# A change to a kernel

A Trainium2 kernel in raw Bass. Each change is traced through the code before it is run; then its result is given, and at the end why.

## The inputs

From the reference program:

~~~python
D_MODEL = 1024
BATCH = 1
SEQ = 256
DEPTH = 2
GRID_W = 64
N_MIXERS = 4
GROUP_WIDTH = D_MODEL // N_MIXERS
HEAD_DIM = 64
Q_BLOCK = 128
EPS = 1e-6
NA_HEADS = GROUP_WIDTH // HEAD_DIM
NA_WIN_ROWS = 8
NA_WIN_COLS = 16
DIFF_HEADS = GROUP_WIDTH // HEAD_DIM
DIFF_QK_DIM = HEAD_DIM // 2
DIFF_V_DIM = HEAD_DIM
GQA_HEADS = GROUP_WIDTH // HEAD_DIM
GQA_KV_HEADS = GQA_HEADS // 2
ROPE_THETA = 10000.0
MLA_HEADS = GROUP_WIDTH // HEAD_DIM
MLA_Q_LORA = GROUP_WIDTH
MLA_KV_LORA = GROUP_WIDTH // 2
MLA_NOPE_DIM = HEAD_DIM
MLA_ROPE_DIM = HEAD_DIM // 2
MLA_V_DIM = HEAD_DIM
D_FF = -(-8 * D_MODEL // (3 * 256)) * 256
IN_SIZES = (
    NA_HEADS * HEAD_DIM, NA_HEADS * HEAD_DIM, NA_HEADS * HEAD_DIM,
    DIFF_HEADS * 2 * DIFF_QK_DIM, DIFF_HEADS * 2 * DIFF_QK_DIM, DIFF_HEADS * DIFF_V_DIM,
    GQA_HEADS * HEAD_DIM, GQA_KV_HEADS * HEAD_DIM, GQA_KV_HEADS * HEAD_DIM,
    MLA_Q_LORA, MLA_KV_LORA, MLA_ROPE_DIM,
)
IN_WIDTH = sum(IN_SIZES)
DEPTH_2 = 4
def setup_inputs(seed=0):
    out = dict(first_inputs(seed))
    for name, value in second_inputs(seed + 1).items():
        if name != "x":
            out[name + "_2"] = value
    return out
def setup_inputs(seed=0):
    import zlib
    import numpy as np
    out = dict(_drawn_inputs(seed))
    spreads = {}
    factors = {'diff_lambda_q2': 3.355,
     'gqa_q_norm': 6.953,
     'gqa_k_norm': 6.639,
     'mla_q_norm': 5.989,
     'mla_kv_norm': 3.4,
     'nsa_q_norm_2': 8.0,
     'nsa_k_norm_2': 8.0,
     'conv_dw_b_2': 6.227,
     'conv_ln_g_2': 4.341,
     'conv_ln_b_2': 8.0,
     'moba_q_norm_2': 8.0,
     'moba_k_norm_2': 8.0}
    for name, (base, spread) in spreads.items():
        noise = np.random.default_rng([zlib.crc32(name.encode()), seed]).standard_normal(out[name].shape)
        drawn = base * np.exp(spread * noise) if base else spread * noise
        out[name] = __import__('jax').numpy.asarray(drawn.astype(out[name].dtype))
    for name, factor in factors.items():
        out[name] = (out[name] * factor).astype(out[name].dtype)
    return out
~~~

## The kernel

This version passes the check below. Parts that the changes do not touch are left out, as marked.

~~~python
import math
from contextlib import ExitStack
import numpy as np
import concourse.bass as bass
from concourse import mybir
F32 = mybir.dt.float32
F32R = mybir.dt.float32r
I32 = mybir.dt.int32
ALU = mybir.AluOpType
ACT = mybir.ActivationFunctionType
AX_X = mybir.AxisListType.X
P = 128
S, D = 256, 1024
TT = S // P
KT = D // P
# ... lines 16 to 18 left out
W = 512
PK = 4
# ... lines 21 to 38 left out
STEP_ORDER = (4, 12, 5, 13, 6, 7, 14, 8, 9, 15, 10, 11, 0, 1, 2, 3, 16, 17, 18, 19)
TURN_LAG = 3
NA_LAST, DF_LAST, GQ_LAST = (max(STEP_ORDER.index(i) for i in range(a, b)) for a, b in ((0, 4), (4, 12), (12, 16)))
NA_FIRST, ML_FIRST = (min(STEP_ORDER.index(i) for i in range(a, a + 4)) for a in (0, 16))
# ... lines 43 to 48 stand in the diff
LAGS = 8
PADDED = S + TAPS + 2
SHIFTED = S + 4 * (LAGS - 1)
LAYERS = [("A", 0), ("A", 1), ("nsa", 0), ("sb", 1), ("conv", 2), ("moba", 3)]
# ... lines 53 to 60 left out
def constant_tables():
# ... lines 62 to 65 left out
    both = {"ident": np.eye(P), "ones": np.ones((P, P))}
# ... lines 67 to 83 left out
        "before": tiles(np.where(t[:, None] < t[None, :], 0.0, NEG))[:, np.r_[0:S, S + P:2 * S]],
# ... lines 85 to 92 left out
    at, where = 0, {}
# ... lines 94 to 101 left out
        self.before = -1
# ... lines 103 to 113 left out
        p.before = self.holder.get(p.slot, -1)
# ... lines 115 to 119 left out
class Phase:
    def __init__(self, kind, counts=None, chunks=None, out=None, gain=None, layer=None, post=None,
                 row=None, l=None, uq=None, ukv=None, cmp=None, variant=None,
                 first=None, n=None, per=None, ups=None, downs=None, kt=None):
        self.kind, self.counts = kind, counts or {}
        self.chunks, self.out, self.gain, self.layer, self.post = chunks, out, gain, layer, post
# ... lines 126 to 130 left out
        self.before = None
        self.row, self.l, self.uq, self.ukv, self.cmp = row, l, uq, ukv, cmp
        self.variant, self.first, self.n, self.per, self.ups, self.downs, self.kt = variant, first, n, per, ups, downs, kt
def add_gemm(plan, w, k_rows, width, out, order=None, between=None, cuts=None):
    chunks = []
    kt_all = k_rows // P
    if cuts is None:
        cuts = [(n0, min(W, width - n0)) for n0 in (range(0, width, W) if order is None else [W * c for c in order])]
    for n0, n in cuts:
        pieces = []
        for k0 in range(0, kt_all, PK):
            kt = min(PK, kt_all - k0)
            pieces.append((plan.add([(0, kt, n, ("rows", w, k0, n0))]), k0, kt))
        chunks.append((n0, n, pieces))
        if between and len(chunks) - 1 in between:
            between[len(chunks) - 1]()
    ph = Phase("gemm", chunks=chunks, out=out)
    if out == "proj":
        ph.counts = {"evac_a": len(chunks), "evac_d": len(chunks)}
# ... lines 150 to 156 stand in the diff
def make_plan(A):
    plan, phases = Plan(), []
    def norm(gain_col, layer, post=None):
        phases.append(Phase("norm", gain=gain_col, layer=layer, post=post,
                            counts={"ss_ready": TT, "rstd_ready": 1, "hT_tr": KT // 2, "hT_hi": KT, "hT_lo": KT}))
# ... lines 162 to 164 left out
    def mix_counts(base):
        c = dict(base)
        c.update({"hT_hi": KT, "hT_lo": KT})
        return c
    for index, (kind, l) in enumerate(LAYERS):
        if kind == "A":
# ... lines 171 to 179 left out
            c.update({"prep": 1, "lat_sq": 4, "gq_root": 1, "gq_prep": 1, "ml_prep": 1, "lat_a": 2, "lat_d": 2,
                      "na_flip": 1, "na_ready": NA_H, "aux_tr": 2, "aux_hi": 3, "aux_lo": 3,
                      "lam_ready": 1, "lam_exp": 1, "hT_tr": 1, "kcat_a": 2, "od_ready": 1, "od_taken": 2})
            phases.append(Phase("mixA", l=l, uq=uq, ukv=ukv, counts=c))
# ... lines 184 to 193 left out
            def up(c):
                for k0 in (0, PK):
                    plan.add([(0, PK, CH_A, ("rows", gu, k0, c * CH_A)),
                              (PK * CH_A, PK, CH_A, ("rows", gu, k0, FF_A + c * CH_A))], ring=3)
# ... lines 198 to 200 left out
                plan.add([(0, 2, D, ("rows", down, 2 * (c - 1), 0))], ring=3)
            plan.add([(0, 2, D, ("rows", down, 2 * (n - 1), 0))], ring=3)
            plan.align()
# ... lines 204 to 210 stand in the diff
            if kind == "conv":
                phases.append(add_gemm(plan, A["conv_w_in_2"][0], D, width, "gated", (2, 0, 3, 1)))
            elif kind == "nsa":
# ... lines 214 to 219 left out
                g1.counts["tab_ready"] = 1
            else:
                g1 = add_gemm(plan, A[kind + "_w_in_2"][0], D, width, "proj")
                g1.counts["tab_ready"] = 1 if kind == "moba" else 0
            if kind != "conv":
                phases.append(g1)
            if kind == "nsa":
# ... lines 227 to 230 left out
                phases.append(Phase("nsa", cmp=cmp_pieces, counts=c))
                g1.mix = phases[-1]
            elif kind == "sb":
                c = mix_counts({name: H2 for name in ("s_ready", "sb_z", "sb_n", "sb_exp", "sb_log", "sb_sp", "sb_sum",
                                                      "sb_diff", "sb_prob", "pt_ready", "pt_evac", "o_done")})
                phases.append(Phase("sb", counts=c))
                g1.mix = phases[-1]
            elif kind == "conv":
# ... lines 239 to 241 left out
                phases.append(Phase("conv", counts=c))
            else:
                c = mix_counts(units(8, 8, 8))
                c.update({"prep": 4, "heads_sq": 4, "heads_root": 2, "heads_scaled": 4})
                phases.append(Phase("moba", counts=c))
# ... lines 247 to 254 left out
            def up_b(c):
                for k0 in (0, PK):
                    plan.add([(0, PK, W, ("rows", w_up, k0, c * CH_B))])
            def down_b(c):
                for n0 in (0, W):
                    plan.add([(0, PK, W, ("rows", w_down, PK * c, n0))])
# ... lines 261 to 263 left out
                down_b(c - 1)
            down_b(n - 1)
            phases.append(Phase("ffn", variant="B", first=first, n=n, per=4, ups=2, downs=2, kt=PK,
                                counts={"half_kept": 2 * n, "r_ready": 2 * n, "r2_ready": 2 * n, "act_hi": 2 * n, "act_lo": 2 * n, "x_written": 2 * TT}))
# ... lines 268 to 273 stand in the diff
class Tally:
    def __init__(self):
        self.n = {}
    def __getitem__(self, name):
        return self.n.get(name, 0)
    def advance(self, phase):
        for name, k in phase.counts.items():
# ... lines 281 to 294 left out
SEMS = ["x_landed", "const_landed", "second_landed", "vec_landed", "vec_later_landed", "row_landed", "na_landed", "post_landed",
        "out_stored", "hi_ready", "lo_ready", "piece_used", "x_written", "ss_ready", "rstd_ready", "tile_done", "y_sq", "hT_tr", "hT_hi",
        "hT_lo", "evac_a", "evac_d", "s_ready", "s_max", "p_exp", "p_norm", "pt_ready", "pt_evac", "o_done",
# ... lines 298 to 301 left out
def first_second_block(nc, A, out, conv_rows, where_both, where_first, where_second):
    plan, phases = make_plan(A)
    with ExitStack() as ctx:
# ... lines 305 to 308 left out
        sem = {name: ctx.enter_context(nc.semaphore(name)) for name in SEMS}
# ... lines 310 to 317 left out
        hT_hi, hT_lo = hT[:, :, 0, :], hT[:, :, 1, :]
# ... lines 319 to 324 left out
        both = sb("both", [P, where_both["ones"][1]])
# ... lines 326 to 352 left out
        c_rec = small[:, 202:218]
        acc = ps("acc", [P, 4, W])
        tr = ps("tr", [P, 2, W])
# ... lines 356 to 361 stand in the diff
            return (up, acc)[i][:, t, :]
        def flip_bank(j):
            return (tr, up)[j // 2][:, j % 2, :]
# ... lines 365 to 374 left out
        ident = cb("ident")
# ... lines 376 to 592 left out
        def _(sp):
            def load(ps_, i=None):
                p0 = ps_[0]
                if p0.before >= 0:
                    sp.wait_ge(sem["lo_ready"], along(i, ps_, lambda p: p.before + 1))
                for j, (at, kt, n, (what, w, *where)) in enumerate(p0.parts):
                    if what == "taps":
                        src = w[where[0]:where[0] + 16].rearrange("l p n -> p l n")
                    else:
                        k0 = along(i, ps_, lambda p: p.parts[j][3][2])
# ... lines 603 to 605 left out
                    sp.dma_start(piece_view(raw, p0.slot, at, kt, n), src).then_inc(raw_landed[p0.slot], 16)
            sp.dma_start(both[:, :], A["both"]).then_inc(sem["const_landed"], 16)
            sp.dma_start(x[:, :, :], A["x"][0].rearrange("(t p) d -> p t d", p=P)).then_inc(sem["x_landed"], 16)
            def load_rows(vectors, landed):
                for r0, dst, name in vectors:
                    v = A[name].rearrange("l (k c) -> (l k) c", c=P)
                    sp.dma_start(dst[r0:r0 + v.shape[0], :], v).then_inc(sem[landed], 16)
# ... lines 613 to 615 left out
            def load_later_vectors():
# ... lines 617 to 619 left out
                sp.dma_start(vec_rows[1][24:88, :], pos).then_inc(sem["vec_later_landed"], 16)
                taps = A["conv_dw_w_2"][0].rearrange("j (k c) -> (j k) c", c=P)
                for half in range(2):
                    rows_here = VEC_ROWS[2 + half]
                    sp.dma_start(vec_rows[2 + half][0:rows_here, :], taps[P * half:P * half + rows_here, :])\
                      .then_inc(sem["vec_later_landed"], 16)
            def load_first():
                sp.dma_start(region[:, 2048:2048 + n_first], A["first"]).then_inc(sem["row_landed"], 16)
            def load_layer_rows(l):
                for dst, src in rows[ROWS_PER_LAYER * l:ROWS_PER_LAYER * (l + 1)]:
                    sp.dma_start(dst, src).then_inc(sem["row_landed"], 16)
# ... lines 631 to 637 stand in the diff
                beside.update({begins + SLOTS: lambda: load_layer_rows(1), begins + SLOTS + 1: load_second_bias})
            def load_fixed(at):
                load([plan.pieces[at]])
# ... lines 641 to 643 left out
            for ph in phases:
                if ph.kind == "ffn":
# ... lines 646 to 651 left out
                    with sp.Fori(0, ph.n - 2) as i:
# ... lines 653 to 662 left out
            sp.wait_ge(sem["x_written"], total["x_written"] - TT)
            sp.dma_start(rows_view[:, :, 0:W], x[:, :, 0:W]).then_inc(sem["out_stored"], 16)
            for t in range(TT):
                sp.wait_ge(sem["x_written"], total["x_written"] - 1 + t)
                sp.dma_start(rows_view[:, t, W:D], x[:, t, W:D]).then_inc(sem["out_stored"], 16)
            sp.wait_ge(sem["out_stored"], 16 * (1 + TT))
        @block.gpsimd
        def _(pool):
# ... lines 671 to 728 left out
            def rows_out(k0, u):
                pool.dma_start(rows_of(k0, u.shape[1]), u).then_inc(sem["rows_out"], 16)
# ... lines 731 to 775 left out
        def _(act):
# ... lines 777 to 783 left out
            def split_hi(ps_, i=None):
                p0 = ps_[0]
                act.wait_ge(raw_landed[p0.slot], along(i, ps_, lambda p: p.landed))
                if p0.before >= 0:
                    act.wait_ge(sem["piece_used"], along(i, ps_, lambda p: p.before + 1))
                nc.scalar.activation(w_hi[:, p0.slot, 0:p0.floats], raw[:, p0.slot, 0:p0.floats], ACT.Copy)\
                    .then_inc(sem["hi_ready"], 1)
            def split_next(k=2):
                for _ in range(k):
                    if split_at[0] < len(plan.pieces):
                        split_hi([plan.pieces[split_at[0]]])
# ... lines 795 to 804 stand in the diff
                if n["x_written"]:
                    act.wait_ge(sem["x_written"], n["x_written"])
                for t in range(TT):
                    nc.scalar.activation(h[:, t, :], x[:, t, :], ACT.Square, accum_out=ss[:, t:t + 1])\
# ... lines 809 to 811 left out
            def y_square(bank, t, b, scale=float(D) ** -0.5):
                nc.scalar.activation(proj[:, t, W * b:W * b + W], bank, ACT.Square,
                                     scale=scale, accum_out=ss[:, 2 + 2 * t + b:3 + 2 * t + b]).then_inc(sem["y_sq"], 1)
            def gemm(ph):
                for i, (n0, w, pieces) in enumerate(ph.chunks):
                    if ph.mix is not None and (ph.mix.kind, i) == ("nsa", 5):
                        nsa_ahead(ph.mix)
                    else:
                        split_next(1 if i == 0 and ph.out == "proj" and ph.opens.before == "y" else 2)
# ... lines 821 to 826 left out
                    if ph.out == "y":
                        act.wait_ge(sem["tile_done"], n["tile_done"] + i + 1)
# ... lines 829 to 860 left out
            def rows_padded(j, base):
                act.wait_ge(sem["pt_ready"], base + j + 1)
                nc.scalar.activation(padded_rows(j), pairs(tr[:, j % 2, :]), ACT.Copy).then_inc(sem["pt_evac"], 1)
            def gated(ph, i, n0, w, pieces):
                if i == 0:
                    act.wait_ge(sem["tap_tr"], n["tap_tr"] + 1)
                    taps = up[:, 0, 0:4 * LAGS * KT].rearrange("p (q j k) -> p q j k", q=4, j=LAGS)
                    nc.scalar.activation(lag_taps, taps[:, :, :, 0:CONV_PE], ACT.Copy).then_inc(sem["tap_evac"], 1)
# ... lines 869 to 882 left out
            def vectors_out(slabs, turned):
                act.wait_ge(sem["vec_tr"], turned)
# ... lines 885 to 888 left out
            def evac_job(j, dst, scale, base):
                act.wait_ge(sem["pt_ready"], base + j + 1)
                src = tr[0:dst.shape[0], j % 2, 0:dst.shape[1] * S].rearrange("p (a s) -> p a s", s=S)
                nc.scalar.activation(dst, src, ACT.Copy, scale=scale).then_inc(sem["pt_evac"], 1)
# ... lines 893 to 906 left out
            def nsa_job(jj, j):
                act.wait_ge(sem["pt_ready"], n["pt_ready"] + jj + 1)
                src = tr[:, jj % 2, :].rearrange("p (a s) -> p a s", s=S)
                nc.scalar.activation(jobs_for("nsa")[j][1], src, ACT.Copy).then_inc(sem["pt_evac"], 1)
            def cmp_hi(ph, b):
# ... lines 912 to 914 left out
                nc.scalar.activation(aux_hi[:, 0:960], x_tap, ACT.Copy).then_inc(sem["aux_hi"], 1)
# ... lines 916 to 919 left out
            def cmp_raw(ph, b):
                act.wait_ge(sem["piece_used"], ph.cmp[b][1] + 1)
                nc.scalar.activation(c_raw[b], up[0:30, b, 0:HD2], ACT.Copy).then_inc(sem["cmp_raw"], 1)
# ... lines 923 to 944 left out
            def A_1(ph):
                if ph.l == 0:
                    vectors_out((1, 2, 3), 2)
                for k in range(3):
                    act.wait_ge(sem["aux_tr"], n["aux_tr"] + (1 if k < 2 else 2))
                    g = 96 + 2 * ph.l + k if k < 2 else 100 + ph.l
                    nc.scalar.activation(aux_hi[:, S * k:S * k + S], tr[:, k // 2, S * (k % 2):S * (k % 2) + S],
                                         ACT.Copy, scale=gain_col[:, g:g + 1]).then_inc(sem["aux_hi"], 1)
            def A_2(ph):
                split_next(1)
                act.wait_ge(sem["piece_used"], ph.uq + 1)
                nc.scalar.activation(proj[:, 0, 2048:2432], up[:, 0, 0:384], ACT.Copy).then_inc(sem["lat_a"], 1)
                act.wait_ge(sem["piece_used"], ph.ukv + 1)
                nc.scalar.activation(proj[:, 0, A_IN:A_IN + W], tr[:, 0, :], ACT.Copy).then_inc(sem["lat_a"], 1)
            def A_3(ph):
                act.wait_ge(sem["lat_a"], n["lat_a"] + 2)
                act.wait_ge(sem["lat_d"], n["lat_d"] + 2)
                for t in range(TT):
                    kv = proj[:, t, A_IN:A_IN + W].rearrange("p (h c) -> p h c", h=ML_H)
                    nc.scalar.activation(kcat[:, t, :, 0:HD], kv[:, :, 0:HD], ACT.Copy).then_inc(sem["kcat_a"], 1)
# ... lines 965 to 1002 left out
            def mix_out_hi(ks, n_o):
                act.wait_ge(sem["o_done"], n["o_done"] + n_o)
                for k in ks:
                    nc.scalar.activation(hT_hi[:, k, :], accT[:, k, :], ACT.Copy).then_inc(sem["hT_hi"], 1)
# ... lines 1007 to 1014 left out
            def mix_A(ph):
                def pair_out_hi(ks):
                    for k in ks:
                        nc.scalar.activation(hT_hi[:, k, :], accT[:, O_PLACE[k], :], ACT.Copy).then_inc(sem["hT_hi"], 1)
                steps = pair_steps()
                for i in range(STEPS_EARLY, len(steps) + TURN_LAG + 1):
# ... lines 1021 to 1028 left out
                    if i == DF_LAST + 8:
                        act.wait_ge(sem["hT_tr"], n["hT_tr"] + 1)
# ... lines 1031 to 1040 left out
                    if i == DF_LAST + 5:
                        act.wait_ge(sem["o_done"], n["o_done"] + DF_LAST + 1)
                        nc.scalar.activation(h[:, 0, 512:1024], acc[:, 1, :], ACT.Square).then_inc(sem["od_taken"], 1)
                        nc.scalar.activation(h[:, 0, 0:512], acc[:, 1, :], ACT.Copy).then_inc(sem["od_taken"], 1)
# ... lines 1045 to 1102 left out
            def mix_conv(ph):
# ... lines 1104 to 1122 left out
                for k in range(KT + 1):
# ... lines 1124 to 1127 left out
                    if k >= 1:
                        act.wait_ge(sem["silu_ready"], n["silu_ready"] + k)
                        nc.scalar.activation(hT_hi[:, k - 1, :], silu[:, k - 1, :], ACT.Copy).then_inc(sem["hT_hi"], 1)
            def ffn(ph):
# ... lines 1132 to 1135 left out
                for i, steps in ffn_schedule(ph, act):
# ... lines 1137 to 1159 left out
                    else:
                        next_piece(0)
                        if steps[0] > 0:
                            act.wait_ge(sem["piece_used"], along(i, steps, used))
                            act.wait_ge(sem["r2_ready"], along(i, steps, lambda c: n["r2_ready"] + c))
                            for half, sums in ((gate_scaled, right_sums[0]), (up_scaled, right_sums[1])):
                                nc.scalar.activation(pairs(half), sums, ACT.Copy).then_inc(sem["half_kept"], 1)
# ... lines 1167 to 1174 left out
                    for j in range(jobs):
                        act.wait_ge(sem["r2_ready"], along(i, steps, lambda c: n["r2_ready"] + jobs * c + j + 1))
                        src = (ffn_product if ph.variant == "A" else ffn_r2)[:, W * j:W * j + W]
                        nc.scalar.activation((last_hi if final else aux_hi)[:, W * j:W * j + W], src, ACT.Copy)\
                            .then_inc(sem["act_hi"], 1)
# ... lines 1180 to 1184 left out
                if ph.variant == "A":
                    for t in range(TT):
                        for b in range(2):
                            if (t, b) == (1, 1):
                                act.wait_ge(sem["piece_used"], end)
                            else:
                                act.wait_ge(sem["tile_done"], n["tile_done"] + t + 1)
# ... lines 1192 to 1206 left out
        def _(dve):
# ... lines 1208 to 1232 left out
            def root_of(dst, a, t):
# ... lines 1234 to 1239 left out
                mark(nc.vector.scalar_tensor_tensor(out=v, in0=t, scalar=ROOT_C, in1=t, op0=ALU.add, op1=ALU.mult))
                dve.wait_ge(sem["dve_step"], done[0] - 1)
                link(nc.vector.scalar_tensor_tensor(out=dst, in0=a, scalar=ROOT_B, in1=dst, op0=ALU.add, op1=ALU.mult))
# ... lines 1243 to 1252 stand in the diff
                    turned_lo(ph, range(KT // 2))
                if ph.before == "y":
                    y_added(W, D)
                turned_lo(ph, range(KT // 2, KT))
                if ph.before == "y" and ph.layer is not None:
# ... lines 1258 to 1260 left out
            def gemm(ph):
                dve.wait_ge(sem["rstd_ready"], n["rstd_ready"])
                for i, (n0, w, pieces) in enumerate(ph.chunks):
# ... lines 1264 to 1266 left out
                    else:
                        split_next(1 if i == 0 and ph.out == "proj" and ph.opens.before == "y" else 2)
# ... lines 1269 to 1272 left out
                    if ph.out == "y":
                        for t in range(TT):
                            dve.wait_ge(sem["y_sq"], n["y_sq"] + 2 * i + t + 1)
                            if (i, t) != (len(ph.chunks) - 1, 1):
# ... lines 1277 to 1299 left out
                    elif ph.out == "x":
                        for t in range(TT):
                            xt = x[:, t, n0:n0 + w]
                            nc.vector.tensor_tensor(xt, xt, sum_bank(ph, i, t), ALU.add).then_inc(sem["x_written"], 1)
# ... lines 1304 to 1309 left out
            def y_gain(ph, bank, t, b, scale=None):
                dve.wait_ge(sem["post_landed"], 16 * (ph.row + 1))
                c = slice(W * b, W * b + W)
# ... lines 1313 to 1317 left out
            def add_y(last_gain):
                sums = ss[:, 6:8]
                halves = ss[:, 2:6].rearrange("p (t b) -> p t b", b=2)
                mean = newton[:, 0:TT]
# ... lines 1322 to 1329 stand in the diff
                    c = slice(first, end)
                    nc.vector.scalar_tensor_tensor(out=x[:, t, c], in0=h[:, t, c], scalar=rstd[:, t:t + 1],
                                                   in1=x[:, t, c], op0=ALU.mult, op1=ALU.add)\
                        .then_inc(sem["x_written"], 1)
# ... lines 1334 to 1374 left out
            def mix_out_lo(ks):
                for k in ks:
                    dve.wait_ge(sem["hT_hi"], n["hT_hi"] + 2 * (k // 2) + 2)
                    nc.vector.tensor_tensor(hT_lo[:, k, :], accT[:, k, :], f32(hT_hi[:, k, :]), ALU.subtract)\
                        .then_inc(sem["hT_lo"], 1)
# ... lines 1380 to 1405 left out
            def A_2(ph):
# ... lines 1407 to 1410 left out
                nc.vector.tensor_copy(proj[:, 1, A_IN:A_IN + W], tr[:, 1, :]).then_inc(sem["lat_d"], 1)
# ... lines 1412 to 1460 left out
            def mix_A(ph):
# ... lines 1462 to 1476 left out
                def pair_out_lo(ks, landed):
                    dve.wait_ge(sem["hT_hi"], n["hT_hi"] + landed)
                    for k in ks:
                        nc.vector.tensor_tensor(hT_lo[:, k, :], accT[:, O_PLACE[k], :], f32(hT_hi[:, k, :]), ALU.subtract)\
                            .then_inc(sem["hT_lo"], 1)
# ... lines 1482 to 1601 left out
                    nc.vector.tensor_tensor(sb_logit[i], up[:, i % 2, 0:SEEN], c2("before"), ALU.add)\
# ... lines 1603 to 1617 left out
            def mix_conv(ph):
# ... lines 1619 to 1652 left out
                for k in range(KT):
                    dve.wait_ge(sem["hT_hi"], n["hT_hi"] + k + 1)
                    nc.vector.tensor_tensor(hT_lo[:, k, :], silu[:, k, :], f32(hT_hi[:, k, :]), ALU.subtract)\
                        .then_inc(sem["hT_lo"], 1)
            def ffn(ph):
# ... lines 1658 to 1668 left out
                for i, steps in ffn_schedule(ph, dve):
# ... lines 1670 to 1678 left out
                    if ph.variant == "B":
# ... lines 1680 to 1687 left out
                        if steps[0] > 0:
                            dve.wait_ge(sem["act_lo"], along(i, steps, lambda c: n["act_lo"] + 2 * c))
# ... lines 1690 to 1697 left out
                    if ph.variant == "A":
# ... lines 1699 to 1710 left out
                        else:
# ... lines 1712 to 1721 left out
                            dve.wait_ge(sem["act_lo"], along(i, steps, lambda c: n["act_lo"] + c))
# ... lines 1723 to 1729 left out
                    for j in range(jobs):
                        dve.wait_ge(sem["act_hi"], along(i, steps, lambda c: n["act_hi"] + jobs * c + j + 1))
                        src = (ffn_product if ph.variant == "A" else ffn_r2)[:, W * j:W * j + W]
                        hi, lo = (last_hi, last_lo) if steps[0] == ph.n - 1 else (aux_hi, aux_lo)
                        nc.vector.tensor_tensor(lo[:, W * j:W * j + W], src, f32(hi[:, W * j:W * j + W]),
                                                ALU.subtract).then_inc(sem["act_lo"], 1)
# ... lines 1736 to 1740 left out
                if ph.variant == "A":
                    for t in range(TT):
                        for b in range(2):
                            dve.wait_ge(sem["y_sq"], n["y_sq"] + 2 * t + b + 1)
# ... lines 1745 to 1747 left out
                else:
                    for b in range(2):
# ... lines 1750 to 1753 left out
                        for t in range(TT):
                            if b == 1 and ph.then is None:
                                dve.wait_ge(*((sem["tile_done"], n["tile_done"] + 1) if t == 0 else (sem["piece_used"], end)))
                            xt = x[:, t, W * b:W * b + W]
                            nc.vector.scalar_tensor_tensor(out=xt, in0=acc[:, 2 * t + b, :], scalar=rstd_sq[:, t:t + 1],
                                                           in1=xt, op0=ALU.mult, op1=ALU.add)\
                                .then_inc(sem["x_written"], 1)
# ... lines 1761 to 1769 left out
        def _(pe):
            n = Tally()
            def three(dst, hi, lo, whi, wlo, first, last):
# ... lines 1773 to 1786 stand in the diff
                if ph.before is None:
                    pe.wait_ge(sem["x_landed"], 16)
                    pe.wait_ge(sem["vec_evac"], 1)
                    turn_x((0, 1, 2, 3))
                    return
                if ph.layer is None:
# ... lines 1793 to 1807 stand in the diff
            def high_first(dst, k0, whi, wlo):
                for k in range(k0, k0 + PK):
# ... lines 1810 to 1815 stand in the diff
                return last
            def high_first_rows(ph, k0, whi, wlo):
                for k in range(k0, k0 + PK):
                    pe.wait_ge(sem["hT_hi"], n["hT_hi"] - KT + k + 1)
                    for t in range(TT):
                        dst, hi = sum_bank(ph, 0, t), hT_hi[:, k, P * t:P * t + P]
                        nc.tensor.matmul(dst, hi, whi[:, k - k0, :], start=k == 0, stop=False)
                        nc.tensor.matmul(dst, hi, wlo[:, k - k0, :], start=False, stop=False)
                for k in range(k0, k0 + PK):
                    pe.wait_ge(sem["hT_lo"], n["hT_lo"] - KT + k + 1)
                    for t in range(TT):
                        last = nc.tensor.matmul(sum_bank(ph, 0, t), hT_lo[:, k, P * t:P * t + P], whi[:, k - k0, :],
                                                start=False, stop=k == KT - 1)
                return last
            def gemm(ph):
                place = {k: j for j, k in enumerate(ph.order or range(KT))}
                for i, (n0, w, pieces) in enumerate(ph.chunks):
# ... lines 1833 to 1840 left out
                    for p, k0, kt in pieces:
# ... lines 1842 to 1844 left out
                        if ph.high and i == 0:
                            last = high_first_rows(ph, k0, whi, wlo)
                            last.then_inc(sem["piece_used"], 1)
                            continue
                        by_y = ph.opens is not None and ph.opens.before == "y" and i == 0
                        for t in range(TT):
                            if by_y and t == 0:
                                last = high_first(sum_bank(ph, i, 0)[:, 0:w], k0, whi, wlo)
# ... lines 1853 to 1860 stand in the diff
                                             hT_lo[:, kk, P * t:P * t + P], whi[:, k, :], wlo[:, k, :],
                                             kk == 0, kk == KT - 1)
                            if ph.out == "y" and t == 0 and p == pieces[-1][0]:
                                last.then_inc(sem["tile_done"], 1)
                            if ph.opens is not None and ph.opens.before == "x" and (i, k0, t) == (0, 0, 0):
                                second_half()
                            if ph.out == "x" and (i, k0, t) == (1, PK, 0):
                                first_half()
                            if ph.mix is not None and ph.mix.kind == "mixA" and (i, k0, t) == (4, PK, 0):
                                jobs_latent()
                        last.then_inc(sem["piece_used"], 1)
                        if ph.mix is not None and ph.mix.kind == "mixA" and (i, k0) == (4, 0):
                            jobs_early()
                        if ph.out == "gated" and (i, k0) == (0, 0):
                            lag_turn()
                        if ph.out == "gated" and (i, k0) == (2, 0):
# ... lines 1877 to 1880 left out
                        if ph.mix is not None and (ph.mix.kind, i, k0) == ("nsa", 5, 0):
# ... lines 1882 to 1908 left out
            def lag_turn():
                pe.wait_ge(sem["pad_ready"], n["pad_ready"] + 1)
                pe.wait_ge(sem["hT_lo"], n["hT_lo"])
# ... lines 1912 to 1941 left out
            def cmp_turn(b):
                pe.wait_ge(sem["cmp_raw"], n["cmp_raw"] + 2 - b)
                nc.tensor.transpose(up[:, b, HD2:HD2 + 30], c_raw[b], ident[0:30, 0:30]).then_inc(sem["cmp_tr"], 1)
# ... lines 1945 to 2050 left out
            def mix_A(ph):
# ... lines 2052 to 2057 left out
                def diff_turn():
# ... lines 2059 to 2063 left out
                    last.then_inc(sem["hT_tr"], 1)
                steps = pair_steps()
                for i in range(STEPS_EARLY, len(steps) + TURN_LAG + 1):
# ... lines 2067 to 2088 left out
                    if i > TURN_LAG:
# ... lines 2090 to 2092 left out
                        if j == NA_FIRST:
                            pe.wait_ge(sem["hT_lo"], n["hT_lo"] + 2)
                        if j == ML_FIRST:
                            pe.wait_ge(sem["hT_lo"], n["hT_lo"] + 4)
# ... lines 2097 to 2229 left out
            def high_first_tiles(slot, j, which):
# ... lines 2231 to 2233 left out
                for k in range(PK):
                    kk = PK * j + k
                    pe.wait_ge(sem["hT_hi"], n["hT_hi"] - KT + kk + 1)
# ... lines 2237 to 2242 stand in the diff
                    for a in which:
                        last = nc.tensor.matmul(first_sums[a], weights(w_hi, a, k), hT_lo[:, kk, :], start=False,
                                                stop=kk == KT - 1)
                return last
            def ffn(ph):
                jobs = ph.kt // 2
                def hidden(i, steps):
                    for j in range(ph.ups):
# ... lines 2251 to 2258 left out
                                pe.wait_ge(sem["g_ready"], along(i, steps, lambda c: n["g_ready"] + c - 1))
                                pe.wait_ge(sem["u_ready"], along(i, steps, lambda c: n["u_ready"] + c - 1))
                        if ph.variant == "A" and steps[0] == 0:
# ... lines 2262 to 2268 stand in the diff
                            if ph.variant == "A" and steps[0] == 1 and (j, a) == (0, 3):
                                pe.wait_ge(sem["rows_taken"], n["rows_taken"] + 1)
                            for k in range(PK):
                                kk = PK * j + k
                                if steps[0] == 0 and a == 0:
                                    pe.wait_ge(sem["hT_lo"], n["hT_lo"] - KT + kk + 1)
                                if ph.variant == "B":
                                    at = W * k + P * a
# ... lines 2277 to 2279 left out
                                nc.tensor.matmul(bank, w_hi[:, slot, at:at + P],
                                                 hT[:, kk, :, :].rearrange("p j s -> p (j s)"), start=kk == 0, stop=False)
                                last = nc.tensor.matmul(bank[:, 0:S], w_lo[:, slot, at:at + P], hT_hi[:, kk, :],
                                                        start=False, stop=kk == KT - 1)
                            if steps[0] == 0 and (j, a) == (0, 1):
                                second_half()
# ... lines 2286 to 2290 left out
                def down(i, steps, first, final):
                    act_hi, act_lo = (last_hi, last_lo) if final else (aux_hi, aux_lo)
                    for j in range(ph.downs):
# ... lines 2294 to 2297 left out
                        for t in range(TT):
                            if ph.variant == "A" and final and t == 1:
                                for b in (0, 1):
# ... lines 2301 to 2304 left out
                                    if b == 0:
                                        last.then_inc(sem["tile_done"], 1)
                                continue
                            for k in range(ph.kt):
                                c = S * k + P * t
                                if (j, t, k % 2) == (0, 0, 0):
                                    pe.wait_ge(sem["act_lo"],
# ... lines 2312 to 2317 left out
                            if ph.variant == "A" and final and t == 0:
                                last.then_inc(sem["tile_done"], 1)
                            if ph.then is not None and ph.variant == "B" and final and (j, t) == (1, 0):
                                first_half()
                            if ph.then is None and final and (j, t) == (1, 0):
                                last.then_inc(sem["tile_done"], 1)
# ... lines 2324 to 2353 left out
~~~

## The check

Each version is built for the chip and then run in the instruction-level simulator with its race detector on. The run must end, and the outputs must be finite and agree with the reference within bounds. A version can fail by a data race, a semaphore race, a deadlock, NaN or inf, wrong values, a read of memory that it has not written, or a refusal by the build. The simulator fills memory that was never written with NaN and refuses most reads of bytes that still belong to an earlier tile.

## Change 1, to the kernel above

~~~diff
--- before.py
+++ after.py
@@ -43,6 +43,7 @@
 STEPS_EARLY = 2
 JOBS_LATENT, JOBS_EARLY, JOBS_A = 4, 8, 10
 EARLY = 4
+Y_PARTS = 5
 ROOT_SCALE, ROOT_A, ROOT_B, ROOT_C, ROOT_D = 0.7230461836, -3.0690829754, 2.7561373711, -0.6536818147, 0.8933810592
 CONV_TILES, CONV_FIRST = (0, 1, 2, 3, 4, 5), 4
 QUAD = 32
@@ -150,7 +151,7 @@
     elif out == "gated":
         ph.counts = {"pad_ready": 1, "tap_tr": 1, "tap_evac": 1, "evac_a": len(chunks) // 2, "evac_d": len(chunks) // 2}
     elif out == "y":
-        ph.counts = {"tile_done": len(chunks), "y_sq": TT * len(chunks), "x_written": 3 * TT}
+        ph.counts = {"tile_done": len(chunks), "y_sq": TT * len(chunks), "x_written": Y_PARTS * TT}
     else:
         ph.counts = {"x_written": TT * len(chunks)}
     return ph
@@ -204,7 +205,7 @@
             phases.append(Phase("ffn", variant="A", first=first, n=n, per=3, ups=2, downs=1, kt=2, row=2 * l + 1,
                                 counts={"diag_ready": 1, "rows_done": 1, "rows_taken": 1, "half_kept": 2 * (n - 1), "g_scaled": n, "g_ready": n - 1,
                                         "u_ready": n - 1, "r_ready": n, "r2_ready": n,
-                                        "act_hi": n, "act_lo": n, "tile_done": 2, "y_sq": 2 * TT, "x_written": 3 * TT}))
+                                        "act_hi": n, "act_lo": n, "tile_done": 2, "y_sq": 2 * TT, "x_written": Y_PARTS * TT}))
         else:
             width = {"nsa": NSA_IN, "sb": 3 * D, "conv": 2 * D, "moba": 3 * D}[kind]
             norm(32 + 8 * l, index)
@@ -268,6 +269,8 @@
     for a, b in zip(phases, phases[1:]):
         if b.kind == "norm":
             a.then, b.before = b, ("y" if a.out == "y" or a.variant == "A" else "x")
+            if b.before == "y":
+                b.counts["hT_tr"] = KT // 2 + KT // 4
         if a.kind == "norm":
             b.opens = a
     return plan, phases
@@ -356,6 +359,9 @@
         up = ps("up", [P, 2, W])
         def norm_bank(j):
             return (tr, up)[j // 2][:, j % 2, :]
+        def turned(by_y, k):
+            j, at = (k % 4, k // 4) if by_y else (k // 2, k % 2)
+            return norm_bank(j)[:, S * at:S * at + S]
         def sum_bank(ph, i, t):
             if ph.out in ("proj", "gated"):
                 return acc[:, 2 * (i % 2) + t, :]
@@ -631,7 +637,7 @@
             beside = {SLOTS: load_first, SLOTS + 1: load_later_vectors, SLOTS + 3: lambda: load_layer_rows(0),
                       SLOTS + 5: lambda: load_bias(sp, 0)}
             def load_second_bias():
-                sp.wait_ge(sem["x_written"], 3 * TT)
+                sp.wait_ge(sem["x_written"], Y_PARTS * TT)
                 load_bias(sp, 1)
             if LAYERS[1:2] == [("A", 1)]:
                 begins = [ph.chunks[0][2][0][0] for ph in phases if ph.kind == "gemm" and ph.out == "proj"][1]
@@ -795,10 +801,12 @@
                         split_at[0] += 1
             def norm(ph):
                 for k in range(KT):
-                    if k % 2 == 0:
-                        act.wait_ge(sem["hT_tr"], n["hT_tr"] + k // 2 + 1)
+                    if ph.before == "y" and k < KT // 2:
+                        act.wait_ge(sem["hT_tr"], n["hT_tr"] + k + 1)
+                    elif k % 2 == 0:
+                        act.wait_ge(sem["hT_tr"], n["hT_tr"] + k // 2 + 1 + (KT // 4 if ph.before == "y" else 0))
                     g = gain_col[:, ph.gain + k:ph.gain + k + 1]
-                    nc.scalar.activation(hT_hi[:, k, :], norm_bank(k // 2)[:, S * (k % 2):S * (k % 2) + S], ACT.Copy,
+                    nc.scalar.activation(hT_hi[:, k, :], turned(ph.before == "y", k), ACT.Copy,
                                          scale=g).then_inc(sem["hT_hi"], 1)
                 if ph.before == "y" and ph.layer is not None:
                     split_next(1)
@@ -1243,10 +1251,10 @@
                 return nc.vector.scalar_tensor_tensor(out=dst, in0=v, scalar=ROOT_D, in1=dst, op0=ALU.add, op1=ALU.mult)
             def turned_lo(ph, ks):
                 for k in ks:
-                    dve.wait_ge(sem["hT_hi"], n["hT_hi"] + 2 * (k // 2) + 2)
+                    dve.wait_ge(sem["hT_hi"], n["hT_hi"] + (k + 1 if ph.before == "y" else 2 * (k // 2) + 2))
                     g = gain_col[:, ph.gain + k:ph.gain + k + 1]
                     nc.vector.scalar_tensor_tensor(
-                        out=hT_lo[:, k, :], in0=norm_bank(k // 2)[:, S * (k % 2):S * (k % 2) + S], scalar=g,
+                        out=hT_lo[:, k, :], in0=turned(ph.before == "y", k), scalar=g,
                         in1=f32(hT_hi[:, k, :]), op0=ALU.mult, op1=ALU.subtract).then_inc(sem["hT_lo"], 1)
             def norm(ph):
                 if ph.before != "x":
@@ -1322,8 +1330,8 @@
                 link(nc.vector.scalar_tensor_tensor(out=mean, in0=halves[:, :, 0], scalar=EPS, in1=halves[:, :, 1],
                                                     op0=ALU.add, op1=ALU.add))
                 link(root_of(rstd[:, 0:TT], mean, sums))
-                y_added(0, W // 2)
-                y_added(W // 2, W)
+                for k in range(KT // 2):
+                    y_added(P * k, P * k + P)
                 last_gain()
             def y_added(first, end):
                 for t in range(TT):
@@ -1773,14 +1781,18 @@
                 nc.tensor.matmul(dst, hi, whi, start=first, stop=False)
                 nc.tensor.matmul(dst, hi, wlo, start=False, stop=False)
                 return nc.tensor.matmul(dst, lo, whi, start=False, stop=last)
-            def turn_x(js):
+            def turn_x(js, by_y=False):
                 for j in js:
-                    for k in range(2):
+                    for k in range(2 * j, 2 * j + 2):
                         for t in range(TT):
-                            c = P * (2 * j + k)
-                            last = nc.tensor.transpose(norm_bank(j)[:, S * k + P * t:S * k + P * t + P], x[:, t, c:c + P],
+                            last = nc.tensor.transpose(turned(by_y, k)[:, P * t:P * t + P], x[:, t, P * k:P * k + P],
                                                        ident)
                     last.then_inc(sem["hT_tr"], 1)
+            def turn_block(k):
+                pe.wait_ge(sem["x_written"], n["x_written"] - (Y_PARTS - 1) * TT + TT * k)
+                for t in range(TT):
+                    last = nc.tensor.transpose(turned(True, k)[:, P * t:P * t + P], x[:, t, P * k:P * k + P], ident)
+                last.then_inc(sem["hT_tr"], 1)
             def norm(ph):
                 if ph.before == "x":
                     return
@@ -1793,15 +1805,14 @@
                     keep_clock(acc[:, 3, 0:S], 6)
                 else:
                     keep_clock(up[:, 1, 0:S], 6)
-                for j in range(2):
-                    pe.wait_ge(sem["x_written"], n["x_written"] - 2 * TT + TT * j)
-                    turn_x((j,))
+                for k in range(2):
+                    turn_block(k)
             def keep_clock(bank, count):
                 for _ in range(count):
                     nc.tensor.matmul(bank, cb("ones"), both[:, 0:S], start=True, stop=True)
-            def second_half():
+            def second_half(by_y=False):
                 pe.wait_ge(sem["x_written"], n["x_written"])
-                turn_x((2, 3))
+                turn_x((2, 3), by_y)
             def first_half():
                 pe.wait_ge(sem["x_written"], n["x_written"] + 2)
                 turn_x((0, 1))
@@ -1810,6 +1821,8 @@
                     pe.wait_ge(sem["hT_hi"], n["hT_hi"] - KT + k + 1)
                     nc.tensor.matmul(dst, hT_hi[:, k, 0:P], whi[:, k - k0, :], start=k == 0, stop=False)
                     nc.tensor.matmul(dst, hT_hi[:, k, 0:P], wlo[:, k - k0, :], start=False, stop=False)
+                    if k + 2 < KT // 2:
+                        turn_block(k + 2)
                 for k in range(k0, k0 + PK):
                     pe.wait_ge(sem["hT_lo"], n["hT_lo"] - KT + k + 1)
                     last = nc.tensor.matmul(dst, hT_lo[:, k, 0:P], whi[:, k - k0, :], start=False, stop=k == KT - 1)
@@ -1853,8 +1866,8 @@
                                 continue
                             for k in range(kt):
                                 kk = k0 + k
-                                if by_y and (k0, k) == (0, 2):
-                                    second_half()
+                                if by_y and (k0, k) == (0, 3):
+                                    second_half(True)
                                 if i == 0 and t == 0:
                                     pe.wait_ge(sem["hT_lo"], n["hT_lo"] - KT + place[kk] + 1)
                                 last = three(sum_bank(ph, i, t)[:, 0:w], hT_hi[:, kk, P * t:P * t + P],
@@ -2237,6 +2250,8 @@
                     for a in which:
                         nc.tensor.matmul(first_sums[a], weights(w_hi, a, k), hT_hi[:, kk, :], start=kk == 0, stop=False)
                         nc.tensor.matmul(first_sums[a], weights(w_lo, a, k), hT_hi[:, kk, :], start=False, stop=False)
+                    if 0 in which and kk + 2 < KT // 2:
+                        turn_block(kk + 2)
                 for k in range(PK):
                     kk = PK * j + k
                     pe.wait_ge(sem["hT_lo"], n["hT_lo"] - KT + kk + 1)
@@ -2262,7 +2277,7 @@
                             for tiles_ in (((0, 1), (2,), (3,)) if j == 0 else ((0,), (1,), (2,), (3,))):
                                 last = high_first_tiles(slot, j, tiles_)
                                 if j == 0 and tiles_ == (2,):
-                                    second_half()
+                                    second_half(True)
                             last.then_inc(sem["piece_used"], 1)
                             continue
                         for a in range(4):
~~~

### Trace

1. Hunks in order.
- `Y_PARTS = 5` is a new constant.
- Both y phases (gemm "y", ffn "A") count `x_written` as `Y_PARTS * TT` = 10 instead of 6.
- A norm with `before == "y"` counts `hT_tr` as 4 + 2 = 6.
- `turned(by_y, k)` maps a block to a PSUM half bank: by_y gives bank k%4, half k//4; otherwise bank k//2, half k%2.
- `load_second_bias` on SP waits for 10.
- The ACT norm has new `hT_tr` thresholds and `turned`.
- The DVE `turned_lo` waits for k+1 when by_y, and reads `turned`.
- `add_y` adds four 128-column blocks instead of two 256-column parts.
- PE: `turn_x` takes `by_y`; `turn_block` is new; the norm turns blocks 0 and 1 only; `high_first` and `high_first_tiles` turn blocks 2 and 3; `second_half(True)` moves from k=2 to k=3 in the gemm and keeps its place in ffn A.

2. Count of `x_written`. `y_added(P * k, P * k + P)` for k=0..3 increments TT=2 times each, giving 8; the later `y_added(W, D)` gives 2 more. The total of 10 equals the declared count. With n the tally after the phase, block k is in place at n-10+2(k+1) = n-8+2k. `turn_block` waits for `n["x_written"] - (Y_PARTS - 1) * TT + TT * k` = n-8+2k: n-8 for block 0, n-2 for block 3. `second_half` waits for n. The norm declares no `x_written`, so n is the same in the following gemm or ffn. Exact.

3. Count of `hT_tr`. `turn_block` gives four increments (blocks 0..3) and `turn_x((2, 3), by_y)` gives two (4 and 5, then 6 and 7). The total is 6, as declared. ACT waits n+1..n+4 for k=0..3, and `k // 2 + 1 + KT // 4` gives n+5 at k=4 and n+6 at k=6. Odd k=5 and 7 are covered by the preceding wait. For `before` "x" or None the old values 1..4 remain, and `turned(False, k)` gives the old address.

4. Is every block turned once? The norm turns 0 and 1. In `high_first` with k0=0, k=0 turns block 2, k=1 turns block 3, and k=2 fails `k + 2 < KT // 2`; with k0=4 nothing qualifies. In `high_first_tiles`, `0 in which` holds for (0,1) at j=0, where kk=0 and 1 turn 2 and 3; for j=1 kk starts at 4. Tiles (2,) and (3,) do not contain 0. ffn A always follows the norm after a y gemm, and `by_y` picks gemms whose norm follows y. Other gemms never reach `high_first`. Each block is turned once.

5. Can PE now wait for something that waits for PE? Blocks 2 and 3 are turned only after PE has acquired the first weight piece. DVE's `turned_lo(ph, range(KT // 2))` needs `hT_hi` up to 4, hence block 3. If the split of that piece came after the norm on ACT or DVE, the wait would be circular. But before the change blocks 4..7 already came from `second_half` inside the same piece, and both ACT's k=4..7 and DVE's `turned_lo(ph, range(KT // 2, KT))` stand before the norm's `split_next(1)`. The same piece therefore had to be split before the norm. No new dependency there.
Inside `high_first`, k=0 needs `hT_hi` block 0, already turned; k=1 likewise; k=2 and 3 need blocks turned in trips 0 and 1. ACT converts 0 and 1 without waiting for DVE's lo work. The x blocks come from `add_y`, before `turned_lo`. The cycle does not form.
Lines 1833 to 1840, with other waits at the start, are left out; a wait there for the full `x_written` would be circular. No printed line makes one, and `second_half` performs that wait later at t=1.

6. PSUM, first four blocks. They go to tr0, tr1, up0, up1, first halves. The y gemm's chunk 0 summed in `up` by `(up, acc)[i][:, t, :]`. Could block 2 overwrite it while it is read? ACT's squares of it precede the `y_sq` that DVE awaits, and DVE's gains for every tile but `(len(ph.chunks) - 1, 1)` precede `add_y`. That remaining tile lies in `acc[:, 1]`. Block 2 waits for n-4, after all reads of `up`. `keep_clock` writes up1 in the other case; it and block 3 are both PE writes, in issue order, since the Trainium skill states that matmuls start and complete in program order.

7. PSUM, second four blocks. They share banks with 0..3: block 4 is in tr0 beside block 0. The skill's PSUM page states that two engines on one bank and quadrant collide even at disjoint columns, so every read of 0..3 must be over when `second_half(True)` writes. In the gemm, t=0 of piece k0=0 ran `high_first`, which waited `hT_hi` n-KT+1..4 and `hT_lo` n-KT+1..4. Each increment is attached to the reading instruction on ACT or DVE. Both readers are finished before t=1, k=3. In ffn A, tiles (0,1) make the same waits before tile (2,) and `second_half(True)`. Closed.
Within `second_half`, the first increment comes after 4 (tr0) and 5 (tr1); PE then writes up0 and up1 while ACT reads tr.

8. ACT against DVE. DVE's wait fell from the pair to k+1. When DVE reads block k, ACT may read k+1: bank (k+1)%4, never k%4. Could ACT running four blocks ahead meet it, block 4 against block 0 in tr0? Block 4 exists only after PE saw `hT_lo` for 0..3. Old layouts keep the pair wait. No collision.

9. `first_sums` of ffn A. Could its tile 2 or 3 lie in `tr`, which was free after tiles (0,1) before but now receives blocks 4 and 5? Its definition is left out. The printed order fits sums in `acc`, with the last tile after `second_half`, whose wait ends the read of the last y bank. That is not proved by a printed line and stays a residual doubt.

10. Accumulation bits. The fp32 transposes inside the open group of `high_first` go to tr and up, while the gemm's sums are in `acc` (`out` "proj"). The bits cleared are per bank and quadrant, so the group is safe. No group is open in tr or up at that time in the gemm.

11. SBUF and operands. `y_added` slices 128 columns of `h` and `x`; the union 0..511 matches the old two parts. `last_gain` follows them as before. PE reads of `x` columns 128k..128k+127 follow their wait; `y_added(W, D)` writes only 512 up. Transposes write [128,128] fp32 within one bank, legal for PE. ACT's squares into `h` wait for n, after DVE's last read of `h`.

12. SP's `load_second_bias` wait of 10 is the first y phase's end, as 6 was. The final stores use `total`, whose last increments belong to ffn B, so they shift consistently. `x_written` is incremented only by DVE and `hT_tr` only by PE, so no mixed increments.

13. Weighing. Counts, order, liveness and banks close on printed lines. The riskiest new access is `second_half(True)` writing block 4 into tr0, which held block 0; the `hT_lo` waits in `high_first` and `high_first_tiles` close it. The unseen `first_sums` and the unseen starting waits leave a modest doubt. The forecast is that the version passes.

Verdict before the run: it passes the check (chance of passing: 84 in 100).

### Result

The version passed the check. It also gave the right result on a Trainium2 chip.

## Why change 1 passed

A near version failed with a data race:

~~~text
PsumBankConflict: PSUM bank conflict (core 0): PE WRITE(tr) and the earlier Activation READ(tr) both use PSUM bank 4, partitions 0-31, and nothing orders them: the earlier instruction is Activation instruction #136 and engine PE is only synchronized with Activation instructions through #135.
Prior Instruction I-1215 : ACT Activation wait:S[hT_tr]>=6 out=[dt.float32r@hT_set:[[4096, 128], [1, 256]]] in=[dt.float32@tr_set:[[1024, 128], [1, 256]], 0, dt.float32@vecT_set+16:[[512, 128], [1, 1]], 0] func=ActivationFunctionType.Copy  update:S[hT_hi]++1
[cut]
~~~

From that version to this one (the hunks that bear on the fault; 2 others are left out):

~~~diff
--- before.py
+++ after.py
@@ -360,4 +360,7 @@
         def norm_bank(j):
             return (tr, up)[j // 2][:, j % 2, :]
+        def turned(by_y, k):
+            j, at = (k % 4, k // 4) if by_y else (k // 2, k % 2)
+            return norm_bank(j)[:, S * at:S * at + S]
         def sum_bank(ph, i, t):
             if ph.out in ("proj", "gated"):
@@ -804,5 +807,5 @@
                         act.wait_ge(sem["hT_tr"], n["hT_tr"] + k // 2 + 1 + (KT // 4 if ph.before == "y" else 0))
                     g = gain_col[:, ph.gain + k:ph.gain + k + 1]
-                    nc.scalar.activation(hT_hi[:, k, :], norm_bank(k // 2)[:, S * (k % 2):S * (k % 2) + S], ACT.Copy,
+                    nc.scalar.activation(hT_hi[:, k, :], turned(ph.before == "y", k), ACT.Copy,
                                          scale=g).then_inc(sem["hT_hi"], 1)
                 if ph.before == "y" and ph.layer is not None:
@@ -1249,8 +1252,8 @@
             def turned_lo(ph, ks):
                 for k in ks:
-                    dve.wait_ge(sem["hT_hi"], n["hT_hi"] + 2 * (k // 2) + 2)
+                    dve.wait_ge(sem["hT_hi"], n["hT_hi"] + (k + 1 if ph.before == "y" else 2 * (k // 2) + 2))
                     g = gain_col[:, ph.gain + k:ph.gain + k + 1]
                     nc.vector.scalar_tensor_tensor(
-                        out=hT_lo[:, k, :], in0=norm_bank(k // 2)[:, S * (k % 2):S * (k % 2) + S], scalar=g,
+                        out=hT_lo[:, k, :], in0=turned(ph.before == "y", k), scalar=g,
                         in1=f32(hT_hi[:, k, :]), op0=ALU.mult, op1=ALU.subtract).then_inc(sem["hT_lo"], 1)
             def norm(ph):
@@ -1790,6 +1792,5 @@
                 pe.wait_ge(sem["x_written"], n["x_written"] - (Y_PARTS - 1) * TT + TT * k)
                 for t in range(TT):
-                    last = nc.tensor.transpose(norm_bank(k // 2)[:, S * (k % 2) + P * t:S * (k % 2) + P * t + P],
-                                               x[:, t, P * k:P * k + P], ident)
+                    last = nc.tensor.transpose(turned(True, k)[:, P * t:P * t + P], x[:, t, P * k:P * k + P], ident)
                 last.then_inc(sem["hT_tr"], 1)
             def norm(ph):
@@ -1867,5 +1868,5 @@
                                 kk = k0 + k
                                 if by_y and (k0, k) == (0, 3):
-                                    second_half()
+                                    second_half(True)
                                 if i == 0 and t == 0:
                                     pe.wait_ge(sem["hT_lo"], n["hT_lo"] - KT + place[kk] + 1)
@@ -2277,5 +2278,5 @@
                                 last = high_first_tiles(slot, j, tiles_)
                                 if j == 0 and tiles_ == (2,):
-                                    second_half()
+                                    second_half(True)
                             last.then_inc(sem["piece_used"], 1)
                             continue
~~~

The place most likely to break is PE turning the next block while ACT still converts the last one. `turn_block` waits only on `x_written`, so nothing tells PE that ACT has finished reading.

In the near version `turn_block` wrote `norm_bank(k // 2)`: blocks 0 and 1 shared tr bank 0. The message shows an ACT Copy waiting `S[hT_tr]>=6` and reading tr from its start into the start of the `hT` set, which fits block 0. The PE write is not named; likely it is block 1, issued with no wait on that Copy.

`j, at = (k % 4, k // 4) if by_y else (k // 2, k % 2)` puts blocks 0 to 3 in tr0, tr1, up0 and up1, so no early turn enters a bank that holds an earlier block. ACT and DVE read through the same function. Blocks 4 to 7 do reuse those banks, but `second_half(True)` comes after PE has waited on `hT_hi` and `hT_lo` for blocks 0 to 3.

The deciding rule is in the message and on the Trainium skill's PSUM page: two engines collide on one bank and quadrant, even at disjoint columns. DVE may start at `k + 1`, because ACT's next three blocks lie in other banks, and a block that reuses the bank is turned only after PE has waited on `hT_lo` for blocks 0 to 3.

The trace in hindsight. The forecast was right. Steps 6 to 8 decided it: step 6 placed the first four blocks in four banks, step 7 closed their reuse by blocks 4 to 7 through the `hT_lo` waits, and step 8 separated ACT from DVE. The trace did not put the near version's question directly, PE writing block 1 while ACT reads block 0; it follows only from the placement in step 6.

Step 6 relied on a partly omitted body for DVE's gains and treated only the y gemm, not ffn A's sums. Step 9 left `first_sums` open, and step 5 the omitted starting waits. The pass shows no conflict or deadlock from these in the simulator; the chip run shows only a right result.

To carry over. When a PSUM hand-off is split into smaller pieces, check which bank each new piece lands in against reads of the previous piece still in flight. Disjoint halves of one bank do not separate two engines.
